# A change to a kernel

A Trainium2 kernel in raw Bass. Each change is traced through the code before it is run; then its result is given, and at the end why.

## The inputs

From the reference program:

~~~python
D_MODEL = 2048
BATCH = 1
SEQ = 512
DEPTH = 1
HEAD_DIM = 64
DIFF_HEADS = D_MODEL // 4 // (2 * HEAD_DIM)
FOX_HEADS = D_MODEL // 4 // HEAD_DIM
NSA_HEADS = D_MODEL // 2 // HEAD_DIM
NSA_GROUPS = 4
NSA_HPG = NSA_HEADS // NSA_GROUPS
CMP_BLOCK = 32
CMP_STRIDE = 16
CMP_HIDDEN = 256
SEL_BLOCK = 64
SEL_TOPK = 16
WINDOW = 512
QBLK = 128
NUM_BUCKETS = 32
MAX_DISTANCE = 128
N_GROUPS = 8
EXPERTS_PER_GROUP = 8
N_EXPERTS = N_GROUPS * EXPERTS_PER_GROUP
TOP_K_EXPERTS = 2
D_EXPERT = D_MODEL // 8
MOE_CHUNK = 128
RMS_EPS = 1e-6
NEG_INF = -1e30
SEL_FORCE = 1e4
D_IN = sum(SPLIT_SIZES)
D_MIX = DIFF_HEADS * 2 * HEAD_DIM + FOX_HEADS * HEAD_DIM + NSA_HEADS * HEAD_DIM
kernel_name = "hybrid_diff_fox_nsa_hmoe"
_drawn_inputs = setup_inputs
def setup_inputs(seed: int = 0) -> dict:
    key = jax.random.key(seed)
    ks = jax.random.split(key, 24)
    def nrm(k, shape, scale):
        return jax.random.normal(k, shape, jnp.float32) * scale
    return {
        "x": nrm(ks[0], (BATCH, SEQ, D_MODEL), 1.0),
        "ln1": 1.0 + nrm(ks[1], (DEPTH, D_MODEL), 0.02),
        "w_in": nrm(ks[2], (DEPTH, D_MODEL, D_IN), D_MODEL ** -0.5),
        "diff_lambda": nrm(ks[3], (DEPTH, 4, HEAD_DIM), 0.1),
        "diff_subln": 1.0 + nrm(ks[4], (DEPTH, 2 * HEAD_DIM), 0.02),
        "fox_bf": 1.0 + 3.0 * jax.random.uniform(ks[5], (DEPTH, FOX_HEADS), jnp.float32),
        "cmp_pos_k": nrm(ks[6], (DEPTH, CMP_BLOCK, HEAD_DIM), 0.1),
        "cmp_w1_k": nrm(ks[7], (DEPTH, CMP_BLOCK * HEAD_DIM, CMP_HIDDEN), (CMP_BLOCK * HEAD_DIM) ** -0.5),
        "cmp_w2_k": nrm(ks[8], (DEPTH, CMP_HIDDEN, HEAD_DIM), CMP_HIDDEN ** -0.5),
        "cmp_pos_v": nrm(ks[9], (DEPTH, CMP_BLOCK, HEAD_DIM), 0.1),
        "cmp_w1_v": nrm(ks[10], (DEPTH, CMP_BLOCK * HEAD_DIM, CMP_HIDDEN), (CMP_BLOCK * HEAD_DIM) ** -0.5),
        "cmp_w2_v": nrm(ks[11], (DEPTH, CMP_HIDDEN, HEAD_DIM), CMP_HIDDEN ** -0.5),
        "t5_table": nrm(ks[12], (NUM_BUCKETS, DIFF_HEADS + NSA_HEADS), 0.5),
        "w_out": nrm(ks[13], (DEPTH, D_MIX, D_MODEL), D_MIX ** -0.5),
        "ln2": 1.0 + nrm(ks[14], (DEPTH, D_MODEL), 0.02),
        "router_group_w": nrm(ks[15], (DEPTH, D_MODEL, N_GROUPS), D_MODEL ** -0.5),
        "router_group_b": nrm(ks[16], (DEPTH, N_GROUPS), 0.01),
        "router_expert_w": nrm(ks[17], (DEPTH, D_MODEL, N_EXPERTS), D_MODEL ** -0.5),
        "router_expert_b": nrm(ks[18], (DEPTH, N_EXPERTS), 0.01),
        "w_gate": nrm(ks[19], (DEPTH, N_EXPERTS, D_MODEL, D_EXPERT), D_MODEL ** -0.5),
        "w_up": nrm(ks[20], (DEPTH, N_EXPERTS, D_MODEL, D_EXPERT), D_MODEL ** -0.5),
        "w_down": nrm(ks[21], (DEPTH, N_EXPERTS, D_EXPERT, D_MODEL), D_EXPERT ** -0.5),
        "ln_f": 1.0 + nrm(ks[22], (D_MODEL,), 0.02),
    }
def setup_inputs(seed=0):
    import zlib
    import numpy as np
    out = dict(_drawn_inputs(seed))
    spreads = {}
    factors = {'diff_lambda': 8.0,
     'diff_subln': 13.616,
     'cmp_pos_k': 42.181,
     'router_group_b': 16.552,
     'router_expert_b': 27.818,
     'ln_f': 7.974,
     'cmp_w1_k': 2.998,
     'cmp_w2_k': 2.75,
     'cmp_pos_v': 4.65,
     'ln2': 5.193}
    for name, (base, spread) in spreads.items():
        noise = np.random.default_rng([zlib.crc32(name.encode()), seed]).standard_normal(out[name].shape)
        drawn = base * np.exp(spread * noise) if base else spread * noise
        out[name] = __import__('jax').numpy.asarray(drawn.astype(out[name].dtype))
    for name, factor in factors.items():
        out[name] = (out[name] * factor).astype(out[name].dtype)
    return out
~~~

## The kernel

This version passes the check below. Parts that the changes do not touch are left out, as marked.

~~~python
import math
from contextlib import ExitStack
import numpy as np
import concourse.bass as bass
from concourse import mybir
F32 = mybir.dt.float32
F32R = mybir.dt.float32r
BF16 = mybir.dt.bfloat16
I32 = mybir.dt.int32
U32 = mybir.dt.uint32
ALU = mybir.AluOpType
ACT = mybir.ActivationFunctionType
# ... lines 13 to 17 left out
KT = D // P
# ... lines 19 to 65 left out
STEPS = {"diff": DIFF_STEPS, "fox": FOX_STEPS, "nsa": NSA_STEPS}
UNITS = 4
assert DIFF_HEADS == UNITS and FOX_HEADS == 2 * UNITS and GROUPS == UNITS
HEADS = [(kind, u) for kind in ("diff", "fox", "nsa") for u in range(UNITS)]
ALL = [(g, kind, HEADS[g][1], pr, qb) for g in range(len(HEADS)) for kind, pr, qb in STEPS[HEADS[g][0]]]
START = [[step[0] for step in ALL].index(g) for g in range(len(HEADS))] + [len(ALL)]
FOX0, NSA0 = START[UNITS], START[2 * UNITS]
LOOK = 3
# ... lines 74 to 80 left out
        for name in UNIT_TILES[kind]:
            if kind == "nsa" and name in ("v", "k"):
                a, b = (CVS, CVW) if name == "v" else (CKS, CKW)
                pieces = ((a + u * HD, HD), (b + u * HD, HD))
            elif kind == "nsa":
                pieces = ((CQ + (2 * u + (name == "q1")) * P, P),)
            else:
                pieces = (({"diff": {"q": AQ, "k": AK, "v": AV}, "fox": {"q": BQ, "k": BK, "v": BV}}[kind][name] + u * P, P),)
            out.append((g, name, pieces))
    return out
COLUMNS = column_tiles()
ALL_TILES = len(COLUMNS)
FIRST = [[c[0] for c in COLUMNS].index(g) for g in range(len(HEADS))] + [ALL_TILES]
OUT_LIST = [(m, 1) for m in range(NT)] + [(m, c) for m in range(NT) for c in (2, 3, 0)]
OUT_PIECES = len(OUT_LIST)
LOADS = [len(c[2]) for c in COLUMNS] + OUT_PIECES * [1]
ALL_WEIGHTS = ALL_TILES + OUT_PIECES
LANDED = [16 * sum(LOADS[i] for i in range(n % RING, n + 1, RING)) for n in range(ALL_WEIGHTS)]
def stagings(n, on_act):
    g, name, _ = COLUMNS[n]
    if name == "cmp":
        return 0
    if name == "k":
        return int(HEADS[g][0] == "nsa") if on_act else 1
    if not on_act:
        return 0
    return 2 if name in ("v", "misc") else 1
STAGED_A = [sum(stagings(i, True) for i in range(n)) for n in range(ALL_TILES + 1)]
STAGED_V = [sum(stagings(i, False) for i in range(n)) for n in range(ALL_TILES + 1)]
TURNED = [sum(COLUMNS[i][1] in ("misc", "v") for i in range(n)) for n in range(ALL_TILES + 1)]
def fillings():
    out = [([], []) for _ in range(len(ALL))]
    for g in range(len(HEADS) - 1):
        lo, hi = max(START[g] - LOOK, 0), START[g + 1] - LOOK
        slots = [(n, half) for n in range(lo, hi) for half in range(2 if len(STEPS[HEADS[g][0]]) == NT else 1)]
        if len(slots) < 4:
            (n, half), last = slots[0], slots[-1]
            for i in range(FIRST[g + 1], FIRST[g + 2]):
                out[n][half].append((i, 0, KT, False))
                n, half = last
                if COLUMNS[i][1] == "v":
                    out[n][half].append((i, KT, KT, True))
            continue
        slots = slots[:-1]
        tiles = range(FIRST[g + 1], FIRST[g + 2])
        turns = sum(COLUMNS[i][1] == "v" for i in tiles)
        places, at = len(slots) - turns, 0
        for j, i in enumerate(tiles):
            parts = (j + 1) * places // len(tiles) - j * places // len(tiles)
            assert parts > 0
            for a in range(parts):
                n, half = slots[at]
                out[n][half].append((i, a * KT // parts, (a + 1) * KT // parts, False))
                at += 1
            if COLUMNS[i][1] == "v":
                n, half = slots[at]
                out[n][half].append((i, KT, KT, True))
                at += 1
# ... lines 139 to 145 stand in the diff
def out_group(n):
    return divmod(n - OUT_FIRST, NT) if 0 <= n - OUT_FIRST < NT * NT else None
def split_parts():
# ... lines 149 to 158 stand in the diff
        window = [z for z in range(ends[i - 2] + 1, begins[i]) if places[z][0] < NSA0 or places[z][1] == 1]
        window = window[:-1] if len(window) > 3 else window
        for part in range(4):
            out[places[window[part * len(window) // 4]]].append((i, part))
    return out
SPLIT_V = FIRST[9] + 1
SPLITS = split_parts()
CAP = 64
PASSES = T // CAP
PER = PER_GROUP
SLOTS = 6
CHUNKS = 3 * E_ALL
ONCE = (SLOTS,)
FAST_SLOTS = SLOTS + 1
HALF = PER // 2 * CAP
BANK_ORDER = (0, 2, 1, 3)
TURN4 = (0, 1, 2, 3) * 3 + (0, 2, 3, 0)
TURN3 = (0, 1, 2) * 5 + (0,)
def last_user(turn, j):
    return max((i for i in range(j) if turn[i] == turn[j]), default=None)
assert 2 * CAP == P and CHUNKS % SLOTS == 0 and PER % 2 == 0
def slot_of(n):
    return None if n in ONCE else n if n < SLOTS else (n - len(ONCE)) % FAST_SLOTS
def loads_before(n):
    return sum(slot_of(i) == slot_of(n) for i in range(n))
SLOT_LOADS = [sum(slot_of(i) == s for i in range(CHUNKS - 3)) for s in range(FAST_SLOTS)]
OUT_OF_RANGE = 4096
def constants():
    c = np.zeros((P, C_ALL), np.float32)
    p = np.arange(P)
    c[:, C_IDENT:C_IDENT + P] = np.eye(P, dtype=np.float32)
    c[:, C_TRI:C_TRI + TRI_W] = p[:, None] <= np.arange(TRI_W)[None, :] - 3 * P
    rel = 2 * P - 1 - np.arange(STRIP)
    half = BUCKETS // 2
    n = np.maximum(rel, 0)
    nf = np.maximum(n, half).astype(np.float32)
    large = half + (np.log(nf / np.float32(half)) / np.float32(math.log(MAX_DISTANCE / half))
                    * np.float32(BUCKETS - half)).astype(np.int32)
    bucket = np.where(n < half, n, np.minimum(large, BUCKETS - 1))
    strip = np.zeros((BUCKETS + 1, STRIP), np.float32)
    seen = rel >= 0
    strip[bucket[seen], np.arange(STRIP)[seen]] += 1.0
    strip[BUCKETS - 1, seen] -= 1.0
    strip[BUCKETS, ~seen] = 1.0
    c[:BUCKETS + 1, C_BUCKET:C_BUCKET + STRIP] = strip
    t = np.arange(T).reshape(NT, P)
    end = CMP_STRIDE * np.arange(CMP_PAD) + CMP_BLOCK - 1
    valid = (end[None, None, :] <= t[:, :, None]) & (np.arange(CMP_PAD) < N_CMP)
    c[:, C_CMASK:C_CANY] = np.where(valid, 0.0, NEG).transpose(1, 0, 2).reshape(P, -1)
    c[:, C_CANY:C_DIAG] = valid.any(-1).T
    c[:, C_DIAG:C_IOTA] = np.where(p[None, :] <= p[:, None], 0.0, NEG)
    c[:, C_IOTA:C_TOK] = np.arange(P)
    c[:, C_TOK:C_ROWS] = t.T
    c[:, C_ROWS:] = np.where(np.arange(P) < CAP, np.arange(P), -5000.0)
    return c
class Chain:
    def __init__(self, eng, sem):
        self.eng, self.sem, self.base, self.reg, self.per, self.local = eng, sem, 0, None, 0, 0
# ... lines 217 to 222 left out
    def __call__(self, ins):
        ins.then_inc(self.sem, 1)
        self.local += 1
        if self.reg is None:
# ... lines 227 to 239 left out
ALL_STEPS = len(ALL)
VALUES = [sum(step[1] != "cmp" for step in ALL[:n]) for n in range(ALL_STEPS + 1)]
V_COPIES = [sum(step[1] not in ("cmp", "diff") for step in ALL[:n]) for n in range(ALL_STEPS + 1)]
OUTS = [sum(step[1] in ("diff", "fox", "win", "both") for step in ALL[:n]) for n in range(ALL_STEPS + 1)]
def hybrid_block_moe_kernel(nc, x_in, ln1, w_in, diff_lambda, diff_subln, fox_bf, cmp_pos_k, cmp_w1_k,
# ... lines 245 to 247 left out
    with ExitStack() as ctx:
# ... lines 249 to 257 left out
        KB = 256
# ... lines 259 to 304 left out
        hi = region(MIX0 + 16 * KB, KT, P, memory=rounded)
        lo = region(MIX0 + 24 * KB, KT, P, memory=rounded)
# ... lines 307 to 455 left out
        transposed, pT_copied_a, pT_copied_v = sem("transposed"), sem("pT_copied_a"), sem("pT_copied_v")
        outs_ready, out_done = sem("outs_ready"), sem("out_done")
# ... lines 458 to 509 left out
        def _(sp):
# ... lines 511 to 587 left out
            for n in range(ALL_TILES, ALL_WEIGHTS):
# ... lines 589 to 595 left out
                if n == ALL_TILES + NT + RING + 1:
                    sp.wait_ge(out_done, OUTS[ALL_STEPS])
# ... lines 598 to 661 left out
        def _(pool):
# ... lines 663 to 724 left out
        def _(pe):
# ... lines 726 to 739 left out
            def project_half(tokens, lo, hi):
                for k in range(lo, hi):
# ... lines 742 to 756 left out
            def project(n, out, lo, hi, width=P):
                if lo == 0 and n < SPLIT_V:
                    pe.wait_ge(w_split, n + 1)
                elif lo == 0:
                    pe.wait_ge(w_split_v, n - SPLIT_V + 1)
                high, low = w_high[n % 2], w_low[n % RING]
                for k in range(lo, hi):
                    for i, (w, h) in enumerate(((high, hT_high), (low, hT_high), (high, hT_low))):
                        ins = mm(out, w[:, k, 0:width], h[:, k, :], start=k == 0 and i == 0, stop=k == KT - 1 and i == 2)
                if hi == KT:
                    ins.then_inc(projected, 1)
            def project_unit(n, lo, hi):
                if lo == 0:
# ... lines 770 to 772 left out
                project(n, PJ[:], lo, hi)
# ... lines 774 to 797 left out
                for i in range(t + 1):
                    ins = mm(PT[:, 0, t * FOX_HEADS:(t + 1) * FOX_HEADS], tri[:, 3 * P:4 * P] if i == t else ones,
                             fz[:, 2, i, :], start=i == 0, stop=i == t)
            ins.then_inc(cum_ready, 1)
            pe.wait_ge(flat_ready, 1)
            pe.wait_ge(w1_in, 32)
            H = S[:, 0, 1, 0:4 * GROUPS * N_CMP].rearrange("p (a n) -> p a n", a=4)
            for a in range(4):
                kv, half = a // 2, a % 2
                for k in range(KT):
                    ins = mm(H[:, a, :], w1[kv][:, k, half * P:(half + 1) * P],
                             flat_kv[:, kv, k, :, :].rearrange("p g n -> p (g n)"), start=k == 0, stop=k == KT - 1)
            ins.then_inc(hidden_ready, 1)
            pe.wait_ge(cum_copied_v, 1)
            for t in range(NT):
                ins = nc.tensor.transpose(PT[0:FOX_HEADS, 1, t * P:(t + 1) * P], cq[:, t, :], ident)
            ins.then_inc(cum_turned, 1)
            project(K0, unit0[K0], 0, KT)
            pe.wait_ge(gelu_ready, 1)
            pe.wait_ge(strip_copied, 1)
            for half in range(2):
                ins = mm(Oflat[:, 0:GROUPS * N_CMP], w2k_sb[:, half, :, :].rearrange("p a d -> p (a d)"),
                         gl_h[:, 0, half, :], start=half == 0, stop=half == 1)
            for g in range(GROUPS):
                for half in range(2):
                    ins = mm(Oflat[0:N_CMP, P + g * HD:P + (g + 1) * HD], gl_h[:, 1, half, g * N_CMP:(g + 1) * N_CMP],
                             w2v_sb[:, half, :], start=half == 0, stop=half == 1)
            ins.then_inc(kc_ready, 1)
            pe.wait_ge(cum_copied_a, 1)
            pe.wait_ge(cum_copied_v, 1)
            def scores(n):
                g, kind, u, pr, qb = ALL[n]
                par, q, keys = n % 2, q_live[g % 2], k_live[g % 2]
                if n == START[g]:
                    pe.wait_ge(staged_a, STAGED_A[FIRST[g + 1]])
                    pe.wait_ge(staged_v, STAGED_V[FIRST[g + 1]])
                if n >= 2:
                    pe.wait_ge(exp_done, n - 1)
                for half in range(2):
                    rows = slice(half * HD, (half + 1) * HD)
                    cols = slice(qb * P, (qb + 1) * P)
                    if kind == "cmp":
                        for p2 in range(2):
                            ins = mm(S[:, par, half, p2 * CMP_PAD:(p2 + 1) * CMP_PAD], q[p2][rows, cols],
                                     kcT[rows, u, :], start=True, stop=True)
                    elif kind != "both":
                        W = (qb + 1) * P
                        ins = mm(S[:, par, half, 0:W], q[pr][rows, cols], keys[kind == "win"][rows, 0:W],
                                 start=True, stop=True)
                if kind == "both":
                    W = (qb + 1) * P
                    for win in range(2):
                        for half in range(2):
                            rows = slice(half * HD, (half + 1) * HD)
                            ins = mm(S[:, par, half, win * W:(win + 1) * W], q[pr][rows, cols], keys[win][rows, 0:W],
                                     start=True, stop=True)
                ins.then_inc(scores_ready, 1)
# ... lines 855 to 860 stand in the diff
                    for half in range(1 if kind == "diff" else 2):
                        for kb in range((qb + 1) * (2 if kind == "both" else 1)):
                            ins = nc.tensor.transpose(PT[:, half, kb * P:(kb + 1) * P],
                                                      probs[:, n % 2, half, kb * P:(kb + 1) * P], ident)
                ins.then_inc(transposed, 1)
            def values(n):
                g, kind, u, pr, qb = ALL[n]
                par, v = n % 2, v_live[g % 3]
                pe.wait_ge(pT_copied_a, n + 1)
                pe.wait_ge(pT_copied_v, V_COPIES[n + 1])
                if kind == "cmp":
                    return
                if n == 0:
                    pe.wait_ge(cmp_ready, 1)
                if n >= 2:
                    pe.wait_ge(out_done, OUTS[n - 1])
                if kind == "diff":
                    for kb in range(qb + 1):
                        ins = mm(O[:, par, 0, :], pT[:, 0, kb * P:(kb + 1) * P], v[:, kb, :],
                                 start=kb == 0, stop=kb == qb)
                else:
                    if kind in ("slc", "both"):
                        mm(O[:, pr, 0, :], vblk[:, u, pr * P:(pr + 1) * P], cmp_pT, start=True, stop=False)
                    blocks = [(part, kb) for part in (("slc", "win") if kind == "both" else (kind,)) for kb in range(qb + 1)]
                    for j, (part, kb) in enumerate(blocks):
                        for half in range(2):
                            rows = slice(half * HD, (half + 1) * HD)
                            cols = {"fox": rows, "slc": slice(0, HD), "win": slice(HD, P)}[part]
                            o = O[rows, par if kind == "fox" else pr, 0, :]
                            ins = mm(o, v[:, kb, cols], pT[:, half, j * P:(j + 1) * P],
                                     start=kind == "fox" and kb == 0, stop=part != "slc" and kb == qb)
                ins.then_inc(outs_ready, 1)
            def fill(n, half):
                for tile, lo, hi, turns in filling(n, half):
                    if lo < hi:
                        project_unit(tile, lo, hi)
                    if turns:
                        turn(tile)
            def piece(n):
                return [w[:].rearrange("p k n -> p (k n)").rearrange("p (k n) -> p k n", k=4)
                        for w in (w_high[n % 2], w_low[n % RING])]
            def out_products(out, n, t, first, last):
                c, (w_hi, w_lo) = OUT_LIST[n - ALL_TILES][1], piece(n)
                for i in range(4):
                    for k, (a, b) in enumerate(((mixT_high_r, w_hi), (mixT_high_r, w_lo), (mixT_low_r, w_hi))):
                        ins = mm(out, a[:, 4 * c + i, t * P:(t + 1) * P], b[:, i, :],
                                 start=first and i == 0 and k == 0, stop=last and i == 3 and k == 2)
                return ins
            def fill_out(n):
                if out_group(n) is None:
                    return
                m, t = out_group(n)
                if m == 0 and t == 0:
                    pe.wait_ge(staged_a, STAGED_A[ALL_TILES])
                    pe.wait_ge(staged_v, STAGED_V[ALL_TILES])
                    pe.wait_ge(mix_low, 1)
                else:
                    pe.wait_ge(part_added, NT * m + t)
                if t == 0:
                    pe.wait_ge(w_split, SPLIT_V + m + 1)
                ins = out_products(PJ[:], ALL_TILES + m, t, True, True)
                ins.then_inc(part_ready, 1)
            for n in range(LOOK - 1):
                scores(n)
            fill(0, 0)
            scores(LOOK - 1)
            for n in range(ALL_STEPS):
# ... lines 928 to 936 stand in the diff
            values(ALL_STEPS - 1)
            diff_banks = (PT[:, 0, :], PT[:, 1, :], PJ[:], Oflat)
            turn_banks = (PT[:, 0, :], PT[:, 1, :], Oflat, S[:, 0, 0, :])
            def turn_tile(t):
                for j in range(4):
                    g = 4 * t + j
                    if g >= 4:
                        pe.wait_ge(x2_copied, g - 3)
                    if j == 0:
                        pe.wait_ge(wo_added, NT * (NT - 1) + t + 1)
                    for i in range(4):
                        ins = nc.tensor.transpose(turn_banks[j][:, i * P:(i + 1) * P], x_sb[:, t, 4 * j + i:D:KT], ident)
                    ins.then_inc(x2_transposed, 1)
            pe.wait_ge(diff_ready, 1)
            for u in range(UNITS):
                if u == UNITS - 1:
                    pe.wait_ge(out_done, OUTS[ALL_STEPS])
                for t in range(NT):
                    ins = nc.tensor.transpose(diff_banks[u][:, t * P:(t + 1) * P], diff_rows[:, t, u * P:(u + 1) * P],
                                              ident)
                ins.then_inc(diff_turned, 1)
            for m in range(NT):
                for j in range(3):
                    n = ALL_TILES + NT + 3 * m + j
                    c = OUT_LIST[n - ALL_TILES][1]
                    pe.wait_ge(w_split, SPLIT_V + n - ALL_TILES + 1)
                    if c > 0:
                        pe.wait_ge(mix_low, c)
                    else:
                        pe.wait_ge(diff_low, UNITS)
                    for t in range(NT):
                        if j == 0 and m >= 1:
                            pe.wait_ge(wo_added, NT * (m - 1) + t + 1)
                        ins = out_products(S[:, t // 2, t % 2, :], n, t, j == 0, j == 2)
                        if j == 2:
                            ins.then_inc(wo_ready, 1)
                    if j < 2:
                        ins.then_inc(projected, 1)
            R = N_GROUPS + E_ALL
            def add_logits(t):
                pe.wait_ge(x2_copied, 4 * t + 4)
                for k in range(KT):
                    ins = mm(PJ[:, t * R:(t + 1) * R], hT[:, k, t * P:(t + 1) * P], rw_sb[:, k, :],
                             start=k == 0, stop=k == KT - 1)
                return ins
            pe.wait_ge(rw_ready, 1)
            turn_tile(0)
            for t in range(1, NT):
                turn_tile(t)
                add_logits(t - 1)
            add_logits(NT - 1).then_inc(logits_ready, 1)
            def place_rows(c):
                pe.wait_ge(row_hot_ready, c + 1)
                fence(c)
                for t in range(NT):
                    ins = mm(acc[:, 2, 0:2 * N_GROUPS], row_hot[:, t, :], placed[:, t, :], start=t == 0, stop=t == NT - 1)
                ins.then_inc(rows_ready2, 1)
# ... lines 994 to 1034 left out
            def pick_half(g, h):
# ... lines 1036 to 1041 left out
                for j in range(KT):
# ... lines 1043 to 1046 left out
                    if i is not None:
                        pe.wait_ge(xT_v if i % 2 else xT_a, copies_ahead(0, g) + h * 8 + i // 2 + 1)
                    slots = pick[:, h * HALF:(h + 1) * HALF]
                    mm(place[turn[j]][:, 0:HALF], hi[:, j, :], slots, start=True, stop=False)
                    mm(place[turn[j]][:, 0:HALF], lo[:, j, :], slots, start=False, stop=True).then_inc(picked, 1)
            def pick_rows(c, g, first):
# ... lines 1053 to 1059 left out
                for j in range(KT):
# ... lines 1061 to 1064 left out
                    if i is not None:
                        pe.wait_ge(xT_v if i % 2 else xT_a, copies_ahead(c, g) + (i // 2 + 1))
                    fence(c, g)
                    mm(place[TURN4[j]], hi[:, j, :], pick, start=True, stop=False)
                    mm(place[TURN4[j]], lo[:, j, :], pick, start=False, stop=True).then_inc(picked, 1)
            def chunk_landed(c, g, e8, kind):
                slot = (3 * e8 + kind) % SLOTS
                before = (c - 1) * (CHUNKS // SLOTS) + g * (3 * PER // SLOTS) + (SLOT_LOADS[slot] + (3 * e8 + kind) // SLOTS)
                if isinstance(c, int):
# ... lines 1074 to 1077 left out
                    slot, before = slot_of(n), loads_before(n)
                if not ends_all(c, g, e8):
                    pe.wait_ge(ex_in[slot], before * 16 + 16)
# ... lines 1081 to 1186 left out
        def _(act):
# ... lines 1188 to 1224 left out
            def take_out(n):
                g, name, _ = COLUMNS[n]
# ... lines 1227 to 1242 left out
                else:
                    ins = fn(q_live[g % 2][name == "q1"], unit0.get(n, PJ[:]), ACT.Copy, scale=SIGN[kind] * SCALE)
                ins.then_inc(staged_a, 1)
            def take_turned(n):
                g = COLUMNS[n][0]
                act.wait_ge(turned, TURNED[n + 1])
                if g >= 3:
                    act.wait_ge(outs_ready, VALUES[START[g - 2]])
# ... lines 1251 to 1254 left out
            round_after(0)
            act.wait_ge(strip_ready, 1)
            fn(strip_sb[0:T5_HEADS, :], Oflat[0:T5_HEADS, 0:STRIP], ACT.Copy, scale=-1.0).then_inc(strip_copied, 1)
            def copy_kv(j):
                act.wait_ge(projected, 2 + j)
                for e in range(2):
                    ins = fn(kv2[0:HD, 2 * j + e, :], S[e * HD:(e + 1) * HD, j // 2, j % 2, :], ACT.Copy)
                ins.then_inc(kv_copied_a, 1)
                round_after(1 + j)
            copy_kv(0)
            act.wait_ge(turned, 1)
            fn(fg[:].rearrange("p t n -> p (t n)"), PJ[:, 0:NT * MISC], ACT.Copy).then_inc(staged_a, 1)
            act.wait_ge(staged_a, 2)
            fn(gates, fg[:, :, FOX_HEADS:], ACT.Exp, scale=-1.0).then_inc(g_exp, 1)
            copy_kv(1)
            act.wait_ge(f_in, 1)
            fn(fz[:, 1], fz[:, 0], ACT.Abs).then_inc(f_exp, 1)
            act.wait_ge(f_exp, 1)
            fn(fz[:, 1], fz[:, 1], ACT.Exp, scale=-1.0).then_inc(f_exp, 1)
            act.wait_ge(f_exp, 2)
            fn(fz[:, 1], fz[:, 1], ACT.Ln, bias=1.0).then_inc(f_log, 1)
            copy_kv(2)
            copy_kv(3)
            V0, Q0, K0 = range(FIRST[0], FIRST[1])
            take_out(V0)
            round_after(V0)
            take_turned(V0)
            take_out(Q0)
            round_after(Q0)
            act.wait_ge(cum_turned, 1)
            fn(negc_sb[0:FOX_HEADS, :], PT[0:FOX_HEADS, 1, :], ACT.Copy, scale=-1.0).then_inc(cum_copied_a, 1)
            act.wait_ge(gelu_in, 1)
            fn(gl_a, gl_a, ACT.Tanh, scale=math.sqrt(2 / math.pi)).then_inc(gelu_tanh, 1)
            act.wait_ge(projected, K0 + 1)
            round_after(K0)
            def exps(n):
                g, kind, u, pr, qb = ALL[n]
                par = n % 2
                act.wait_ge(max_ready, n + 1)
                if n >= 2:
                    act.wait_ge(transposed, n - 1)
                if kind == "cmp":
                    ins = fn(probs[:, par, 0, 0:P].rearrange("p (h n) -> p h n", h=2), S[:, par, :, 0:2 * CMP_PAD],
                             ACT.Exp, scale=-1.0)
                elif kind == "both":
                    W = (qb + 1) * P
                    for half in range(2):
                        for win in range(2):
                            keys = slice(win * W, (win + 1) * W)
                            ins = fn(probs[:, par, half, keys], S[:, par, half, keys], ACT.Exp,
                                     bias=nmx_both[:, par, half, win:win + 1], scale=SIGN[kind],
                                     accum_out=rsum_both[:, par, half, win:win + 1])
                else:
                    for half in range(2):
                        ins = fn(probs[:, par, half, 0:(qb + 1) * P], S[:, par, half, 0:(qb + 1) * P], ACT.Exp,
                                 bias=nmx[:, par, half:half + 1], scale=SIGN[kind], accum_out=rsum[:, par, half:half + 1])
                ins.then_inc(exp_done, 1)
# ... lines 1312 to 1317 stand in the diff
            def after_fill(n, half):
                for tile, lo, hi, turns in filling(n, half):
                    if lo < hi == KT:
                        take_out(tile)
# ... lines 1322 to 1330 stand in the diff
                if kind in ("cmp", "slc"):
                    return
                act.wait_ge(outs_ready, VALUES[n + 1])
                if kind == "diff":
                    ins = fn(diff_rows[:, qb, u * P:(u + 1) * P], O[:, n % 2, 0, :], ACT.Copy)
                elif kind == "fox":
                    ins = fn(mixT[:, UNITS + u, cols], O[:, n % 2, 0, :], ACT.Copy)
                else:
                    ins = fn(mixT[:, 2 * UNITS + 2 * u + pr, cols], O[:, pr, 0, :], ACT.Copy)
                ins.then_inc(out_done, 1)
            def round_mix(c):
                act.wait_ge(out_done, OUTS[START[4 * c] if c < 3 else ALL_STEPS])
                fn(mixT_high_r[:, 4 * c:4 * c + 4, :], mixT[:, 4 * c:4 * c + 4, :], ACT.Copy).then_inc(mix_high, 1)
            exps(0)
            exps(1)
            for n in range(ALL_STEPS):
                after_fill(n, 0)
# ... lines 1348 to 1358 stand in the diff
                    root(dss, NT + 1)
                if n == START[-2] - LOOK:
                    act.wait_ge(projected, ALL_TILES)
                    round_mix(1)
                if n == START[-2] + 7:
                    round_mix(2)
            out_copy(ALL_STEPS - 1)
            round_mix(3)
            for u, bank in enumerate((PT[:, 0, :], PT[:, 1, :], PJ[:], Oflat)):
                act.wait_ge(diff_turned, u + 1)
                fn(mixT_high_r[:, u, :], bank, ACT.Copy).then_inc(diff_high, 1)
            for n in range(ALL_TILES + NT, ALL_TILES + NT + 2):
                round_after(n)
            turn_banks = (PT[:, 0, :], PT[:, 1, :], Oflat, S[:, 0, 0, :])
            def turn_copy(g):
                t, j = divmod(g, 4)
                act.wait_ge(x2_transposed, g + 1)
                fn(hT[:, 4 * j:4 * j + 4, t * P:(t + 1) * P], turn_banks[j].rearrange("p (a b) -> p a b", a=4), ACT.Copy)\
                    .then_inc(x2_copied, 1)
            for m in range(NT):
                for t in range(NT):
                    act.wait_ge(wo_added, NT * m + t + 1)
                    n = NT * m + t
                    if n >= 3:
                        act.wait_ge(row2_sum, n - 2)
                    fn(sq[n % 3], x_sb[:, t, m * T:(m + 1) * T], ACT.Square, accum_out=ss2[:, t, m:m + 1])\
                        .then_inc(row2_sum, 1)
                    if m == NT - 1 and t == NT - 2:
                        for g in range(4):
                            turn_copy(g)
                for n in range(ALL_TILES + NT + 3 * m + 2, ALL_TILES + NT + 3 * m + 5):
                    round_after(n)
            for g in range(4, 4 * NT):
                turn_copy(g)
                if g == 4 + NT:
                    for t in range(NT):
                        root(ss[:, t:t + 1], NT + 2 + t)
            act.wait_ge(g_max, 1)
            fn(g_tmp[:, 1], g_tmp[:, 0], ACT.Exp).then_inc(g_exped, 1)
            def split_high(c, g, i, b, q):
                if q == 0:
                    act.wait_ge(xg_in[b], (c * (N_GROUPS // 2) + i) * 16 + 16)
                rows = xg[b].rearrange("r (p k) -> r k p", k=KT)
                fn(hi[:, 4 * q:4 * q + 4, :], rows[:, 4 * q:4 * q + 4, :], ACT.Copy,
                   scale=row_rstd[:, bass.ds(g, 1)]).then_inc(split_a, 1)
            def copy_picked(c, g, first):
                place = first_banks if first else whole_banks
                for j in range(0, KT, 2):
                    act.wait_ge(picked, picks_ahead(c, g) + (j + 1))
                    fn(xT[:, :, j, :], place[TURN4[j]].rearrange("p (h s) -> p h s", h=2), ACT.Copy, scale=ln2_sb[:, j:j + 1])\
                        .then_inc(xT_a, 1)
            def copy_half(g, h):
                place, turn = half_places(g, h)
                for j in range(0, KT, 2):
                    act.wait_ge(picked, picks_ahead(0, g) + h * KT + j + 1)
                    fn(xT[:, 0, j, :], place[turn[j]][:, 0:HALF], ACT.Copy, scale=ln2_sb[:, j:j + 1]).then_inc(xT_a, 1)
            def square_rows(c, g, b):
# ... lines 1416 to 1474 left out
        def _(dve):
# ... lines 1476 to 1537 left out
            def take_out(n):
                g, name, _ = COLUMNS[n]
# ... lines 1540 to 1547 left out
                else:
                    ins = v.tensor_copy(k_live[g % 2][0], unit0.get(n, PJ[:]))
# ... lines 1550 to 1571 left out
            def row_max(n):
                g, kind, u, pr, qb = ALL[n]
# ... lines 1574 to 1598 left out
                    return
                near = min(W, 2 * P)
                if kind == "both":
                    for half in range(2):
                        for win in range(2):
                            sc = S[:, par, half, win * W:(win + 1) * W]
                            b = bias[(u + 1) % 2][:, 2 * pr + half, 2 * P - W:2 * P]
                            ins = v.tensor_tensor_reduce(sc, sc, b, 1.0, -NEG, ALU.add, ALU.min,
                                                         nmx_both[:, par, half, win:win + 1])
                    ins.then_inc(max_ready, 1)
                    return
                if near < W:
                    link(v.tensor_reduce(far_min[:, par, :], S[:, par, :, 0:W - near], AX_X, ALU.min))
                for half in range(2):
                    sc = S[:, par, half, W - near:W]
                    b = bias[0][:, u, 2 * P - near:2 * P] if kind == "diff" else \
                        bias[(u + 1) % 2][:, 2 * pr + half, 2 * P - near:2 * P]
                    ins = v.tensor_tensor_reduce(sc, sc, b, 1.0, far_min[:, par, half:half + 1] if near < W else -NEG,
                                                 ALU.add, ALU.min, nmx[:, par, half:half + 1])
                ins.then_inc(max_ready, 1)
            def normalise(n):
                g, kind, u, pr, qb = ALL[n]
                par, W = n % 2, (qb + 1) * P
                dve.wait_ge(exp_done, n + 1)
                p1, p2 = probs[:, par, 0, 0:W], probs[:, par, 1, 0:W]
                if kind == "cmp":
                    pr4 = probs[:, par, 0, 0:P].rearrange("p (h u n) -> p h u n", h=2, u=2)
                    link(v.tensor_reduce(csum, pr4, AX_X, ALU.add))
                    g4 = gates[:, qb, u * 4:u * 4 + 4].rearrange("p (u h) -> p h u", h=2)
                    link(v.reciprocal(csum, csum))
                    link(v.scalar_tensor_tensor(ccoef, g4, consts[:, C_CANY + qb:C_CANY + qb + 1], csum,
                                                ALU.mult, ALU.mult))
                    ins = v.tensor_tensor(pr4, pr4, bcast(ccoef, 3, CMP_PAD), ALU.mult)
                elif kind == "diff":
                    link(v.reciprocal(rinv[:, par, :], rsum[:, par, :]))
                    link(v.tensor_scalar(p2, p2, rinv[:, par, 1:2], neglam, ALU.mult, ALU.mult))
                    ins = v.scalar_tensor_tensor(p1, p1, rinv[:, par, 0:1], p2, ALU.mult, ALU.add)
                elif kind == "both":
                    link(v.reciprocal(rinv_both[:, par], rsum_both[:, par]))
                    for half in range(2):
                        for win in range(2):
                            p = probs[:, par, half, win * W:(win + 1) * W]
                            gate = NSA_HEADS * (1 + win) + u * 4 + pr * 2 + half
                            ins = v.tensor_scalar(p, p, rinv_both[:, par, half, win:win + 1], gates[:, qb, gate:gate + 1],
                                                  ALU.mult, ALU.mult)
                else:
                    c = rinv[:, par, :]
                    link(v.reciprocal(c, rsum[:, par, :]))
                    which = NSA_HEADS * (1 if kind == "slc" else 2) + u * 4 + pr * 2
                    for half, p in enumerate((p1, p2)):
                        if kind == "fox":
                            ins = v.tensor_scalar(p, p, c[:, half:half + 1], None, ALU.mult)
                        else:
                            ins = v.tensor_scalar(p, p, c[:, half:half + 1], gates[:, qb, which + half:which + half + 1],
                                                  ALU.mult, ALU.mult)
                ins.then_inc(normed, 1)
            def copy_pT(n):
# ... lines 1656 to 1661 stand in the diff
                for tile, part in SPLITS[n, half]:
                    if part == 0:
                        dve.wait_ge(w_rounded, tile + 1)
                    ks = slice(4 * part, 4 * part + 4)
                    ins = v.tensor_tensor(w_low[tile % RING][:, ks, :], ring[tile % RING][:, ks, :],
                                          w_high[tile % 2][:, ks, :].bitcast(F32), ALU.subtract)
                    if part == 3:
                        ins.then_inc(w_split_v, 1)
            md = diff_rows.rearrange("p t (h d) -> p t h d", h=DIFF_HEADS)
            def diff_squares(t):
                link(v.tensor_tensor(squares, md[:, t], md[:, t], ALU.mult))
                link(v.tensor_reduce(dss[:, t * 4:(t + 1) * 4], squares, AX_X, ALU.add))
            def diff_scale(t):
                link(v.tensor_tensor(md[:, t], md[:, t], bcast(drs[:, t * 4:(t + 1) * 4], 2, 2 * HD), ALU.mult))
                link(v.tensor_tensor(md[:, t], md[:, t], bcast(subln_sb, 1, DIFF_HEADS), ALU.mult))
            def after_fill(n, half):
                for tile, lo, hi, turns in filling(n, half):
                    if lo < hi == KT:
                        take_out(tile)
            def add_part(n):
                if out_group(n) is None:
                    return
                m, t = out_group(n)
                if m == 0 and t == 0:
                    dve.wait_ge(x_back, 16 * NT)
                dve.wait_ge(part_ready, NT * m + t + 1)
                xs = x_sb[:, t, m * T:(m + 1) * T]
                v.tensor_tensor(xs, xs, PJ[:], ALU.add).then_inc(part_added, 1)
            row_max(0)
            row_max(1)
            normalise(0)
            for n in range(ALL_STEPS):
                ends_k = any(COLUMNS[tile][1] == "k" and lo < hi == KT for tile, lo, hi, _ in filling(n, 0))
                if n + 2 < ALL_STEPS:
                    row_max(n + 2)
                add_part(n)
                split_quarters(n, 0)
                if ends_k:
                    normalise(n + 1)
                    after_fill(n, 0)
                copy_pT(n)
                if not ends_k and n + 1 < ALL_STEPS:
                    normalise(n + 1)
                after_fill(n, 1)
                split_quarters(n, 1)
                if n == FOX0 + 2:
                    dve.wait_ge(out_done, OUTS[FOX0])
                if n in range(FOX0 + 2, NSA0, 4):
                    diff_squares((n - FOX0) // 4)
                if n == NSA0 - 1:
                    v.tensor_scalar(dss, dss, 1.0 / (2 * HD), EPS, ALU.mult, ALU.add).then_inc(ms_ready, 1)
                if n == NSA0 + 1:
                    dve.wait_ge(root_ready, NT + 1)
                    link(v.reciprocal(drs, dss))
                if n in range(NSA0 + 2, NSA0 + 2 + NT):
                    diff_scale(n - NSA0 - 2)
                if n == NSA0 + 2 + NT:
# ... lines 1719 to 1783 left out
            def split_low(c, g, i, b, q):
# ... lines 1785 to 1788 left out
                v.scalar_tensor_tensor(lo[:, 4 * q:4 * q + 4, :], rows[:, 4 * q:4 * q + 4, :], row_rstd[:, bass.ds(g, 1)],
                                       hi[:, 4 * q:4 * q + 4, :].bitcast(F32), ALU.mult, ALU.subtract).then_inc(split_v, 1)
# ... lines 1791 to 1951 left out
~~~

## The check

Each version is built for the chip and then run in the instruction-level simulator with its race detector on. The run must end, and the outputs must be finite and agree with the reference within bounds. A version can fail by a data race, a semaphore race, a deadlock, NaN or inf, wrong values, a read of memory that it has not written, or a refusal by the build. The simulator fills memory that was never written with NaN and refuses most reads of bytes that still belong to an earlier tile. The race detector takes semaphore waits and drains, with what follows from them, as order. Queue order serves between TensorE's matmuls and transposes, except in the row-tile case below; on another engine it does not order a compute instruction's write after an earlier compute instruction's read, whatever the distance. It also counts as data races, when nothing orders them, two engines on one PSUM bank and 32-partition quadrant, reads included; two matmuls from different row tiles of one tiling mode into one bank and quadrant; and two Pool instructions in which different Q7 cores both read or both write the same 16 partitions, the cores being counted from each operand's start partition. A wait on an engine's compute instruction covers its earlier compute instructions. Most reads of SBUF or PSUM bytes last written under another tensor's name are refused, padding included.

## Change 1, to the kernel above

~~~diff
--- before.py
+++ after.py
@@ -139,7 +139,6 @@
         assert at == len(slots)
     return out
 FILL = fillings()
-BEGINS = {tile: (n, half) for n in range(len(ALL)) for half in range(2) for tile, lo, hi, _ in FILL[n][half] if lo == 0}
 def filling(n, half):
     return FILL[n][half]
 OUT_FIRST = START[-2]
@@ -149,10 +148,10 @@
     places = [(n, half) for n in range(len(ALL)) for half in range(2)]
     begins, ends = {}, {}
     for z, (n, half) in enumerate(places):
-        for tile, lo, hi, _ in FILL[n][half]:
+        for tile, lo, hi, turns in FILL[n][half]:
             if lo == 0:
                 begins[tile] = z
-            if lo < hi == KT:
+            if lo < hi == KT or turns:
                 ends[tile] = z
     out = {place: [] for place in places}
     for i in range(SPLIT_V, ALL_TILES):
@@ -855,6 +854,9 @@
             def transpose_probs(n):
                 g, kind, u, pr, qb = ALL[n]
                 pe.wait_ge(normed, n + 1)
+                if n >= 1:
+                    pe.wait_ge(pT_copied_a, n)
+                    pe.wait_ge(pT_copied_v, V_COPIES[n])
                 if kind == "cmp":
                     ins = nc.tensor.transpose(PT[:, 0, 0:P], probs[:, n % 2, 0, 0:P], ident)
                 else:
@@ -928,9 +930,13 @@
                 if n > 0:
                     fill(n, 0)
                 fill_out(n)
+                filled = any(lo < hi for _, lo, hi, _ in filling(n, 0))
+                if filled:
+                    transpose_probs(n)
                 if n >= 1:
                     values(n - 1)
-                transpose_probs(n)
+                if not filled:
+                    transpose_probs(n)
                 fill(n, 1)
                 if n + LOOK < ALL_STEPS:
                     scores(n + LOOK)
@@ -1312,6 +1318,8 @@
             def copy_pT(n):
                 kind, qb = ALL[n][1], ALL[n][4]
                 act.wait_ge(transposed, n + 1)
+                if VALUES[n]:
+                    act.wait_ge(outs_ready, VALUES[n])
                 w = P if kind == "cmp" else (qb + 1) * P * (2 if kind == "both" else 1)
                 fn(cmp_pT if kind == "cmp" else pT[:, 0, 0:w], PT[:, 0, 0:w], ACT.Copy).then_inc(pT_copied_a, 1)
             finished = []
@@ -1322,9 +1330,11 @@
                         finished.append(tile)
                     if turns:
                         take_turned(tile)
-            def round_finished(before=None):
-                while finished and (before is None or BEGINS.get(finished[0] + 2, before) <= before):
+            def round_finished():
+                while finished:
                     round_after(finished.pop(0))
+            def turns_only(n, half):
+                return n < ALL_STEPS and any(turns and lo == KT for _, lo, _, turns in filling(n, half))
             def out_copy(n):
                 g, kind, u, pr, qb = ALL[n]
                 cols = slice(qb * P, (qb + 1) * P)
@@ -1348,11 +1358,17 @@
                 if n >= 1:
                     out_copy(n - 1)
                 copy_pT(n)
+                turn_first = turns_only(n, 1)
+                if turn_first:
+                    after_fill(n, 1)
                 if n + 2 < ALL_STEPS:
                     exps(n + 2)
-                round_finished()
-                after_fill(n, 1)
-                round_finished(before=(n + 1, 0))
+                if not turns_only(n + 1, 0):
+                    round_finished()
+                if not turn_first:
+                    after_fill(n, 1)
+                    if not turns_only(n + 1, 0):
+                        round_finished()
                 if out_group(n) is not None and out_group(n)[1] == NT - 1:
                     round_after(ALL_TILES + out_group(n)[0])
                 if n == NSA0:
@@ -1656,6 +1672,7 @@
                 kind, qb = ALL[n][1], ALL[n][4]
                 if kind not in ("cmp", "diff"):
                     dve.wait_ge(transposed, n + 1)
+                    dve.wait_ge(outs_ready, VALUES[n])
                     w = (qb + 1) * P * (2 if kind == "both" else 1)
                     v.tensor_copy(pT[:, 1, 0:w], PT[:, 1, 0:w]).then_inc(pT_copied_v, 1)
             def split_quarters(n, half):
~~~

### Trace

1. Hunks in order.
   - `BEGINS` is removed.
   - `split_parts` now counts the turn place in `ends`, which moves the DVE places writing `w_low`.
   - `transpose_probs(n)` on PE (writes PT) gains waits on `pT_copied_a >= n` and `pT_copied_v >= V_COPIES[n]`.
   - The PE loop runs `transpose_probs(n)` ahead of `values(n-1)` when half 0 holds projection work.
   - ACT `copy_pT` (writes `pT`, `cmp_pT`) gains a wait on `outs_ready`.
   - `round_finished` loses its limit, and `turns_only` is new.
   - In the ACT loop, `after_fill(n, 1)` moves before `exps(n + 2)` and before the rounding when `turns_only(n, 1)`. Rounding is skipped when `turns_only(n + 1, 0)`.
   - DVE `copy_pT` gains a wait on `outs_ready`.

2. Sizes. Diff and fox heads have 4 steps each, and 16 fox steps agree with `range(FOX0 + 2, NSA0, 4)`. The step list itself is left out. The fill-in of 16 out groups and the `both` width limit suggest 16 steps per nsa head. Starts are then 0, 4, 8, 12, 16, 20, 24, 28, 32, 48, 64, 80, with end 96. `copy_kv` waits `projected` 2+j, so tile 0 is misc and 1..4 are cmp. V0, Q0, K0 = 5, 6, 7, and head 1 has tiles 8 (v), 9 (q), 10 (k).

3. Does any split window become empty? Head 9 (tiles 33..36) is filled over n = 29..43: tile 33 at 29..31 with its turn at (32,0), 34 at 33..36, 35 at 37..39, 36 at 40..43.
   - Tile 35: `ends[33]` moves from z=62 to z=64, and begins is 74. Candidates 65, 67, 69, 71, 73 drop the last, so the parts sit at 65, 67, 69, 71.
   - Tile 39: `ends[37]`=96, begins 106, parts 97, 99, 101, 103.
   - Tile 36: 73, 73, 75, 77.

   None is empty and tile order is kept.

4. PT overwrite. Does `transpose_probs(n)` write PT while step n-1's copies read it? `pe.wait_ge(pT_copied_a, n)` covers ACT's copy of n-1, and `V_COPIES[n]` counts every DVE copy below n. At n=0 the earlier waits on `cum_copied_a` and `cum_copied_v` stand. This is ordered.

5. pT overwrite. With transposes first, `transposed >= n+1` no longer implies that `values(n-1)` has read `pT`. The new waits `outs_ready >= VALUES[n]` do. Trip 1: VALUES[1]=1, which is values(0). At n=17, 17 values are required, ending with values(16). A cmp step adds none and reads none. `cmp_pT` is covered by the same ACT wait. Both engines' writes close here.

6. Does the PE swap make a cycle? `transpose_probs(n)` needs `normed` n+1. On DVE that is `normalise(n)` in iteration n-1, beside `copy_pT(n-1)`, which needs at most `transpose_probs(n-1)` and values(n-2), both run in PE iteration n-1. ACT `copy_pT(n-1)` needs the same. `values(n-1)` needs `out_done >= OUTS[n-2]`, raised by out_copy(n-3) in ACT iteration n-2. No cycle.

7. O slots. PE's write in `values(n)` against out_copy(n-1): even if both slots share a bank, `pT_copied_a >= n+1` follows out_copy(n-1) on ACT, and a wait on an instruction covers its earlier ones.

8. Postponed rounding. Tile 33 ends at (31,0) and `turns_only(32, 0)` is true, so ACT rounds tile 35 in iteration 32 after exps(34). DVE wants it at (32,1), after row_max(34) has been issued. It is reached. Tile 26: projection ends at (21,1), turn at (22,0), so 28 is rounded in iteration 22 and needed at (23,1). This also holds.

9. Where does `turn_first` hold? In g=7, tile 29 has place (25,0) and its turn is alone at (25,1). Taking it before exps(27) needs only PE's fill(25,1), whose inputs come from earlier ACT work. No cycle shows.

10. g=0 is special: lo=0, hi=1, slots (0,0) and (0,1), fewer than 4. The code puts `(8,0,KT,False)` in (0,0). It puts `(8,KT,KT,True)`, `(9,0,KT,False)`, `(10,0,KT,False)` in (0,1). `turns_only` uses `any(...)`, so `turns_only(0, 1)` is true although two whole projections share the place.

11. ACT iteration 0 is now: after_fill(0,0) takes tile 8 and finished=[8]; copy_pT(0); then the whole of after_fill(0,1), that is take_turned(8), take_out(9), take_out(10); only then exps(2) and `round_finished()`. Formerly `round_finished()` ran with [8] before after_fill(0,1).

12. Who rounds tile 10? The removed `BEGINS.get(finished[0] + 2, ...)` and the two `w_high` slots show that round_after(n) prepares tile n+2. The prologue calls round_after(0..7), reaching tile 9. Tile 10 comes from round_after(8), now behind take_out(10). PE's `project(10)` begins with `pe.wait_ge(w_split, 11)`, and that split needs tile 10 rounded. So `projected` cannot reach 11 until ACT passes take_out(10).

13. Does ACT's take_out(10) wait for `projected >= 11`? Its opening lines are left out. `stagings` gives 0 for a diff k on ACT, so it writes nothing. The printed callers still bear on it. The prologue puts `act.wait_ge(projected, K0 + 1)` right before `round_after(K0)`, which would be needless if round_after waited itself for column tiles. In `after_fill` nothing stands between `take_out(tile)` and `finished.append(tile)`. Yet round_after(10) overwrites w_high[0], which PE reads for tile 10, so some wait on `projected` 11 must come first. The natural place is the top of take_out, before its return for k.

14. With that wait the cycle is: ACT in take_out(10) waits for PE's projection of 10. PE waits for `w_split` 11. The splitter waits for tile 10's rounding. That rounding is later in ACT's own stream. DVE's k take-out waits for the same projection. If the wait lived inside round_after, rounding would run 8, 9, 10 in order and proceed.

15. Ranking. The data hazards of the reordering are closed by the new waits, the riskiest being the `pT` write closed by `outs_ready >= VALUES[n]`. The remaining fault is the first trip of the ACT loop, certain on every schedule if take_out holds the wait that the callers imply. The forecast is a deadlock in iteration 0, with the left-out head of take_out as the uncertainty.

Verdict before the run: it deadlocks (chance of passing: 30 in 100).

### Result

The version passed the check. It also gave the right result on a Trainium2 chip.

## Why change 1 passed

A near version deadlocked:

~~~text
DeadlockException: Deadlock detected!
simulate(): machine quiescent with 29 timeline(s) still parked — deadlock:
  core 0 I-14040: parked on SemWait { wait: SyncWait { sync_type: semaphore, id: 157, ant_name: Some("max_ready"), wait_mode: sem_ge_imm, wait_value: Some(35), wait_reg: None }, receive_overhead_ns: 4 }
  core 0 I-16976: parked on SemWait { wait: SyncWait { sync_type: semaphore, id: 114, ant_name: Some("w_rounded"), wait_mode: sem_ge_imm, wait_value: Some(36), wait_reg: None }, receive_overhead_ns: 7 }
[cut]
~~~

From that version to this one:

~~~diff
--- before.py
+++ after.py
@@ -149,8 +149,8 @@
     begins, ends = {}, {}
     for z, (n, half) in enumerate(places):
-        for tile, lo, hi, _ in FILL[n][half]:
+        for tile, lo, hi, turns in FILL[n][half]:
             if lo == 0:
                 begins[tile] = z
-            if lo < hi == KT:
+            if lo < hi == KT or turns:
                 ends[tile] = z
     out = {place: [] for place in places}
~~~

The version holds because rounding and splitting of tile 35 are reached in compatible order. ACT delays rounding: in iteration 31, `if not turns_only(n + 1, 0):` skips `round_finished()`, since tile 33's turn stands alone at (32,0). The rounding comes in iteration 32, after `exps(34)`, which waits for `max_ready` 35. DVE raises that in `row_max(34)`, at the head of its iteration 32.

With `if lo < hi == KT or turns:`, `ends[33]` is 64. Tile 35's window is 65, 67, 69, 71, 73, the last dropped, so part 0 stands at (32,1), behind `row_max(34)`.

In the near version `ends[33]` is 62. The window is 63, 65, 67, 69, 71, 73, again less the last, and part 0 stands at (31,1). There DVE meets `dve.wait_ge(w_rounded, tile + 1)`, value 36, before it issues `row_max(34)`. ACT waits for `max_ready` 35 before rounding. Both values are in the message. It names no engines, so assigning the two parked instructions to DVE and ACT is likely, from the code.

The deciding rule comes from the code: on each in-order stream, a wait must not precede the increment that the other stream needs before it can satisfy that wait.

The trace in hindsight. Step 13 went wrong, and steps 14 and 15 rest on it. It assumed that ACT's `take_out(10)` waits for `projected` 11. The run rules that out as a blocking wait ahead of tile 10's rounding.

Printed code pointed the other way. Tile 10 is a diff k, for which `stagings` gives ACT 0. The prologue never calls `take_out(K0)` on ACT and writes `act.wait_ge(projected, K0 + 1)` by hand. Later calls of `round_after` for output pieces have no printed `projected` wait beside them, so a wait inside it was a live reading. Step 13 used the same prologue line to argue against that, then step 15 called the fault certain under its assumption.

Steps 3 and 8 hold on recount and contain the real answer: 62 to 64, and (32,1) after `row_max(34)`. Step 15 should have named this as the riskiest place, not the `pT` write, by asking what place 63 would have done.

To carry over. When rounding is postponed past a wait on one engine, recompute where the other engine first waits for that rounding, and check that the increment the first engine needs is issued earlier there. An assumed wait in a helper should be tested against every printed caller.
